# A change to a kernel

A Trainium2 kernel in Tile. Each change is traced through the code before it is run; then its result is given, and at the end why.

## The inputs

From the reference program:

~~~python
D_MODEL = 1024
BATCH = 1
SEQ = 512
DEPTH = 1
HEAD_DIM = 64
POOL_WINDOWS = (2, 4, 8, 16)
POOL_WIDTH = D_MODEL // 4
POOL_GROUP = POOL_WIDTH // len(POOL_WINDOWS)
RWKV_WIDTH = 3 * D_MODEL // 8
RWKV_HEADS = RWKV_WIDTH // HEAD_DIM
DECAY_LORA = 64
ICLR_LORA = 64
GATE_LORA = 128
VRES_LORA = 32
RWKV_GN_EPS = 64e-5
RWKV_COLS = 3 * RWKV_WIDTH + DECAY_LORA + ICLR_LORA + GATE_LORA
MLSTM_WIDTH = D_MODEL - POOL_WIDTH - RWKV_WIDTH
MLSTM_HEADS = MLSTM_WIDTH // HEAD_DIM
MLSTM_CONV = 4
MLSTM_CHUNK = 64
MLSTM_COLS = 4 * MLSTM_WIDTH + 2 * MLSTM_HEADS
D_MIX = POOL_WIDTH + RWKV_WIDTH + MLSTM_WIDTH
D_IN = POOL_WIDTH + RWKV_COLS + MLSTM_COLS
N_EXPERTS = 32
TOP_K = 4
D_FF = D_MODEL
SWIGLU_LIMIT = 7.0
SWIGLU_ALPHA = 1.702
MOE_BLOCK = 256
LN_EPS = 1e-5
DEEPNORM_ALPHA = (2 * DEPTH) ** 0.25
DEEPNORM_BETA = (8 * DEPTH) ** -0.25
kernel_name = 'hybrid_pool_rwkv7_mlstm_moe_deepnorm'
F32 = jnp.float32
~~~

The reference program's inputs, by name, type and shape:

~~~text
x: float32 [1, 512, 1024]
w_in: float32 [1, 1024, 3212]
pool_w: float32 [1, 4, 64, 64]
pool_scale: float32 [1, 256]
rwkv_mu: float32 [1, 1408]
rwkv_w0: float32 [1, 384]
rwkv_w2: float32 [1, 64, 384]
rwkv_a0: float32 [1, 384]
rwkv_a2: float32 [1, 64, 384]
rwkv_g2: float32 [1, 128, 384]
rwkv_kk_scale: float32 [1, 384]
rwkv_ka: float32 [1, 384]
rwkv_rk: float32 [1, 6, 64]
rwkv_lnx_g: float32 [1, 384]
rwkv_lnx_b: float32 [1, 384]
rwkv_v0: float32 [0, 384]
rwkv_v1: float32 [0, 1024, 32]
rwkv_v2: float32 [0, 32, 384]
mlstm_conv_w: float32 [1, 4, 768]
mlstm_conv_b: float32 [1, 768]
mlstm_b_i: float32 [1, 6]
mlstm_b_f: float32 [1, 6]
mlstm_norm_g: float32 [1, 384]
w_out: float32 [1, 1024, 1024]
ln1_g: float32 [1, 1024]
ln1_b: float32 [1, 1024]
router_w: float32 [1, 1024, 32]
router_b: float32 [1, 32]
w_gate_up: float32 [1, 32, 1024, 2048]
b_gate_up: float32 [1, 32, 2048]
w_down: float32 [1, 32, 1024, 1024]
b_down: float32 [1, 32, 1024]
ln2_g: float32 [1, 1024]
ln2_b: float32 [1, 1024]
~~~

## The kernel

This version passes the check below. Parts that the changes do not touch are left out, as marked.

~~~python
import math
from collections import deque
from contextlib import ExitStack
import numpy as np
import concourse.bass as bass
import concourse.tile as tile
from concourse import mybir
import concourse._compat as _compat
def _warn_once_fixed(msg, *args, **kwargs):
    kwargs.pop("level", None)
_compat.warn_once_per_call_stack = _warn_once_fixed
_compat.log.warn_once_per_call_stack = _warn_once_fixed
try:
    bass.log.warn_once_per_call_stack = _warn_once_fixed
except Exception:
    pass
F32 = mybir.dt.float32
F32R = mybir.dt.float32r
BF = mybir.dt.bfloat16
I32 = mybir.dt.int32
U32 = mybir.dt.uint32
AF = mybir.ActivationFunctionType
OP = mybir.AluOpType
AX = mybir.AxisListType
PSUM = bass.MemoryType.PSUM
DRAM = bass.MemoryType.DRAM
T, D, NT, NK = 512, 1024, 4, 8
NE, FF = 32, 1024
KAPPA = math.exp(-0.5)
ALPHA = 2.0 ** 0.25
CAP = 96
OB = 104
PADROWS = 128
CONST_W = {}
def _consts():
    P = np.arange(128)
# ... lines 37 to 43 left out
    sel = np.zeros((128, 128))
# ... lines 45 to 57 left out
    cols["iota32"] = np.tile(np.arange(32)[None], (128, 1))
    cols["iota96"] = np.tile(np.arange(CAP)[None], (128, 1))
# ... lines 60 to 74 left out
CONSTS, CAT = _consts()
PCOLS = [("mu", "rwkv_mu", 11), ("w0", "rwkv_w0", 3), ("a0", "rwkv_a0", 3), ("kks", "rwkv_kk_scale", 3), ("ka", "rwkv_ka", 3),
         ("rk", "rwkv_rk", 3), ("cw", "mlstm_conv_w", 24), ("cb", "mlstm_conv_b", 6), ("ps", "pool_scale", 2)]
PAT, NPR = {}, 0
# ... lines 79 to 81 left out
ORDER = [(1408, 0), (1536, 0), (640, 0), (256, 0), (1024, 0), (0, 0), (128, 0), (768, 1), (384, 1), (1152, 1), (1664, 0), (1792, 0),
         (896, 1), (512, 1), (1280, 1), (1920, 0), (2048, 0), (2944, 1), (2432, 1), (2688, 1), (2176, 0), (2304, 0)]
BLOCKS = [128 * q for q in range(19)] + [2432, 2688, 2944, 3212]
KEPT = "yq"
SLOTS = {k: (2064 if k in "tuws" else 2048, n) for k, n in dict(x=2, y=1, z=1, r=4, l=1, m=4, b=1, t=1, u=1, w=1, s=1, c=1, q=1, k=1).items()}
WC = 536
EARLY, LATE = (0, 1, 5, 6, 7), (2, 3, 4)
def _ring(n, early="rrrxxbrummmwstm", late="zkc", at=17):
    free, out = deque(early), []
    for i in range(n):
        if i == at:
            free.extendleft(late[::-1])
        out.append(free.popleft())
        free.append(out[-1])
    return out
RING = _ring(12 * NE + 16)
FIRST = 18
class Trunk:
    def __init__(self, ctx, tc, a):
        self.ctx, self.tc, self.nc, self.a = ctx, tc, tc.nc, a
    def setup(self):
        nc, tc, a = self.nc, self.tc, self.a
        self.cp = cp = self.ctx.enter_context(tc.tile_pool(name="const", bufs=1))
        self.dp = self.ctx.enter_context(tc.tile_pool(name="dram", bufs=1, space=DRAM))
        self.ident = cp.tile([128, 128], F32, name="ident")
        nc.gpsimd.dma_start(self.ident, a["consts"][:, 0:128])
        self.C = cp.tile([128, CONSTS.shape[1] - 128], F32, name="cst")
        self.c = {k: self.C[:, o - 128:o - 128 + n] for k, (o, n) in CAT.items() if k != "ident"}
        e = cp.tile([128, 2], F32, name="eps")
# ... lines 111 to 113 left out
        self.wd = self.dp.tile([6, T], F32, name="wd")
        self.tab = self.dp.tile([NE * 512, 2], F32, name="tab")
        self.hd = self.dp.tile([T + PADROWS, D], F32, name="hd")
        self.yd, self.yo = (self.dp.tile([T + PADROWS, D], F32, name=n) for n in ("yd", "yo"))
    def params(self):
        nc, a, cp = self.nc, self.a, self.sp
        self.pc = cp.tile([128, NPR], F32, name="pcol")
        nc.gpsimd.dma_start(self.pc, a["pcol"])
        nc.sync.dma_start(self.C, a["consts"][:, 128:])
        self.omm = cp.tile([128, 11], F32, name="omm")
        nc.vector.tensor_scalar(self.omm, self.col("mu", 0, 11), -1.0, 1.0, OP.mult, OP.add)
        self.half = cp.tile([128, 9], F32, name="half")
        for i, key in enumerate(("w0", "a0", "ka")):
            nc.vector.tensor_scalar(self.half[:, 3 * i:3 * i + 3], self.col(key, 0, 3), 0.5, None, OP.mult)
    def slot(self, tag, name, dt=F32):
        n, bufs = SLOTS[tag]
        return (self.kp if tag in KEPT else self.gp).tile([128, n], dt, name=name, tag=tag, bufs=bufs)
    def col(self, key, j, n=1):
        return self.pc[:, PAT[key] + j:PAT[key] + j + n]
    def bank(self, tag="ps"):
        return self.ps.tile([128, 512], F32, name=tag, tag=tag, bufs=4 if tag == "ps" else 2)
    def split(self, src, hi, lo, eng=None):
        nc = self.nc
        self.hi_ins = nc.scalar.activation(hi, src, AF.Copy)
        return (eng or nc.vector).tensor_tensor(lo, src, hi, OP.subtract)
    def wtiles(self, k, n):
        return [self.wp.tile([128, WC], dt, name=nm, tag=nm, bufs=self.wbufs[nm])[:, :k * n].rearrange("p (k c) -> p k c", k=k)
                for nm, dt in (("wraw", F32), ("whi", F32R), ("wlo", F32R))]
    def bcast(self, t, src, n):
        return self.nc.scalar.dma_start(t, bass.AP(tensor=src.tensor, offset=src.offset, ap=[[0, 128], [1, n]]))
    def load_x(self):
        nc = self.nc
        self.xhi = [self.slot("x", f"xhi{q}", F32R)[:, :2048].rearrange("p (k t) -> p k t", k=4) for q in range(2)]
        self.xlo = [self.slot("yz"[q], f"xlo{q}", F32R)[:, :2048].rearrange("p (k t) -> p k t", k=4) for q in range(2)]
        xs = [self.slot("tu"[q], f"xraw{q}")[:, :2048].rearrange("p (k t) -> p k t", k=4) for q in range(2)]
        for q in range(0, NK, 2):
            nc.sync.dma_start(xs[q // 4][:, q % 4:q % 4 + 2], self.a["xT"][128 * q:128 * q + 256].rearrange("(k p) t -> p k t", p=128))
            if q == 0:
                self.wq, self.at = deque(), 0
                self.load_next()
        for k in range(NK):
            self.split(xs[k // 4][:, k % 4], self.xhi[k // 4][:, k % 4], self.xlo[k // 4][:, k % 4], nc.gpsimd if k in (3, 6) else None)
    def load_w(self, c0, n, m, eng=None):
        src = self.a["w_in"][:, NK * c0:NK * (c0 + n)].rearrange("p (k c) -> p k c", k=NK)
        out = []
        for q in range(0, NK, m):
            raw, hi, lo = self.wtiles(m, n)
            self.nc.sync.dma_start(raw, src[:, q:q + m])
            self.split(raw, hi, lo, eng)
            out += [(hi[:, k], lo[:, k]) for k in range(m)]
        return out
    def load_next(self):
        if self.at < len(ORDER):
            c0, pool = ORDER[self.at]
            self.at += 1
            self.wq.append((c0, self.load_w(c0, 128 if c0 < 2432 else 268 if c0 == 2944 else 256, 4 if c0 < 2432 else 2, self.nc.gpsimd if pool else None)))
# ... lines 170 to 182 left out
    def ml_vo(self):
# ... lines 184 to 219 left out
        for i in range(NT):
            V = self.V1[:, i, :, 0:64]
            mean = self.sp.tile([128, 6], F32, name="vmean", bufs=2)
# ... lines 223 to 245 left out
    def ml_gates(self, gt):
        nc = self.nc
        bias = self.sp.tile([6, 2], F32, name="gbias")
# ... lines 249 to 287 left out
    def ml_decays(self):
        nc, QT = self.nc, self.gate_rows
        p = self.bank("pm")
        nc.tensor.matmul(p[:, 0:12], self.c["sel"][0:96], self.wl, start=True, stop=True)
        self.cdec = self.sp.tile([128, 3, 4], F32, name="cdec")
        nc.vector.tensor_copy(self.cdec, p[:, :12].rearrange("p (j i) -> p j i", j=3))
        p = self.bank("pm")
        for i in range(NT):
            nc.tensor.transpose(p[:, i * 128:i * 128 + 128], QT[:, i * 128:i * 128 + 128], self.ident)
        self.Q = self.sp.tile([128, 4, 4, 6], F32, name="Q")
        nc.vector.tensor_copy(self.Q, p.rearrange("p (i q r) -> p i q r", i=4, q=4)[:, :, :, 0:6])
    def ml_ready(self):
        self.ml_decays()
        self.bcast(self.lnxg, self.a["rwkv_lnx_g"], 384)
        nc = self.nc
        self.mlc = [self.slot(n, "mlc") for n in "cz"]
        self.Cb = [z[:, 1536:1926].rearrange("p (j v) -> p j v", j=3) for z in self.sqk]
        self.CF = self.sV1[:, 1560:1950].rearrange("p (j v) -> p j v", j=3)
        for z in self.sqk:
            nc.gpsimd.memset(z[:, 1536:1926], 0.0)
    def ml_scores(self, i):
# ... lines 309 to 312 left out
        DW = s[0][:, 0:768].rearrange("p (h t) -> p h t", h=6)
# ... lines 314 to 332 left out
    def ml_state(self, i, s, st):
        nc = self.nc
        t = slice(i * 128, i * 128 + 128)
        DW = s[0][:, 0:768].rearrange("p (h t) -> p h t", h=6)
# ... lines 337 to 368 left out
    def ml_out(self, i, s):
# ... lines 370 to 374 left out
        mrs = self.sp.tile([128, 4, 6], F32, name="mrs", bufs=2)
# ... lines 376 to 388 left out
    def rsqrt(self, y, v, eps, t):
        nc = self.nc
        i = nc.scalar.activation(y, v, AF.Sqrt, bias=self.eps[eps])
        if self.exp_ins is not None:
            self.after(i, self.exp_ins)
        nc.vector.reciprocal(y, y)
        nc.vector.scalar_tensor_tensor(t, v, eps, y, OP.add, OP.mult)
        nc.vector.scalar_tensor_tensor(t, t, -0.5, y, OP.mult, OP.mult)
        nc.vector.scalar_tensor_tensor(y, t, 1.5, y, OP.add, OP.mult)
    def head_norm(self, src, dst, eps):
        nc, sm = self.nc, self.sp
        st = sm.tile([128, 6, 6], F32, name="bst", bufs=2)
        mv = sm.tile([128, 6, 2], F32, name="bmv", bufs=2)
        rs = sm.tile([128, 4, 6], F32, name="brs", bufs=2)
        for h in range(6):
            nc.vector.bn_stats(st[:, h], src[:, h])
            nc.vector.bn_aggr(mv[:, h], st[:, h])
        self.rsqrt(rs[:, 1], mv[:, :, 1], eps, rs[:, 2])
        nc.vector.scalar_tensor_tensor(rs[:, 3], mv[:, :, 0], -1.0, rs[:, 1], OP.mult, OP.mult)
        for h in range(6):
            nc.scalar.activation(dst[:, h], src[:, h], AF.Identity, bias=rs[:, 3, h:h + 1], scale=rs[:, 1, h:h + 1])
    def pool(self):
# ... lines 411 to 417 left out
        for j in range(2):
# ... lines 419 to 423 left out
            for step in range(2 + 2 * j):
                rows = slice(64, 128) if step == 1 + 2 * j else slice(0, 128)
                s = tmp[:, 512 * (1 + step % 3):512 * (2 + step % 3)]
                nc.vector.tensor_copy(s[rows, 0:n], src[rows, 0:n])
                nc.vector.tensor_tensor(s[rows, n:], src[rows, n:], src[rows, :T - n], OP.add)
                if step == 2 * j:
                    low = s
                src = s
                n *= 2
            for rows, x in ((slice(0, 64), low), (slice(64, 128), s)):
                nc.vector.tensor_tensor(d[rows, 0:16], x[rows, 0:16], c["rc"][rows, 16 * j:16 * j + 16], OP.mult)
                nc.vector.tensor_tensor(d[rows, 0:16], d[rows, 0:16], u[rows, 0:16], OP.subtract)
                nc.vector.scalar_tensor_tensor(d[rows, 16:], x[rows, 16:], c["rp"][rows, j:j + 1], u[rows, 16:], OP.mult, OP.subtract)
            p = self.bank("pm")
            nc.tensor.matmul(p, bd[:, j], d, start=True, stop=True)
# ... lines 439 to 441 left out
    def shift_mix(self, p, j, dst):
        nc = self.nc
        first = nc.scalar.activation(dst, p, AF.Copy, scale=self.omm[:, j:j + 1])
        nc.vector.scalar_tensor_tensor(dst[:, 1:], p[:, :T - 1], self.col("mu", j), dst[:, 1:], OP.mult, OP.add)
        return first
    def rwkv_lora(self):
# ... lines 448 to 454 left out
        self.one = self.sp.tile([128, 4, 129], BF, name="one")
# ... lines 456 to 469 left out
        self.bon = self.sp.tile([128, NT, 3, 2], F32, name="bon")
        self.bonT = self.sp.tile([128, 512], F32, name="bonT")
        nc.gpsimd.memset(self.bonT, 0.0)
        self.Fs = self.sp.tile([128, 3, NT], F32, name="Fs")
# ... lines 474 to 483 left out
        self.Yp = [[sy[:, 1536 + 128 * i:1664 + 128 * i] for i in range(NT)],
                   [s[:, 1792:1920], s[:, 1920:2048], self.sp.tile([128, 128], F32, name="yp"), sm[1][:, 1920:2048]]]
    def rwkv_prep(self, j):
        nc, c = self.nc, self.c
        h = self.half
        def proj(n):
            return self.inproj_T(256 + {"r": 0, "k": 384, "v": 768}[n] + 128 * j, nc.gpsimd if j else None)
# ... lines 491 to 493 left out
        kt, at, bt, u = s1[:, 0:512], s1[:, 1548:2060], nr, kk
        v4 = lambda x: x.rearrange("p (i t) -> p i t", i=4)
        p = self.bank()
        nc.tensor.matmul(p, self.w2t[0:64, j * 128:(j + 1) * 128], self.wdad[0:64], start=True, stop=True)
# ... lines 498 to 502 left out
        mid = self.sp.tile([128, 4, 1], F32, name="mid", bufs=2)
# ... lines 504 to 537 left out
        def flip(src, dst, eng):
            p = self.bank()
            for i in range(NT):
                nc.tensor.transpose(p[:, i * 128:(i + 1) * 128], src[:, i * 128:(i + 1) * 128], self.ident)
            (nc.scalar.activation(dst, p.rearrange("p (i c) -> p i c", i=NT), AF.Copy) if eng else
             nc.vector.tensor_copy(dst, p.rearrange("p (i c) -> p i c", i=NT)))
# ... lines 544 to 559 left out
    def rwkv_scores(self, j, first=False):
# ... lines 561 to 565 left out
        if first:
            ps = [self.bank() for _ in range(2)]
            for i in range(NT):
                ti = slice(i * 128, i * 128 + 128)
                for hh in range(2):
                    rows = slice(64 * hh, 64 * hh + 64)
                    nc.tensor.matmul(ps[hh][:, ti], bt[rows, ti], at[rows, ti], start=True, stop=True)
            for i in range(NT):
                for hh in range(2):
                    nc.vector.tensor_tensor(self.M[i][0][:, 2 * j + hh], ps[hh][:, i * 128:i * 128 + 128], mk[:, 0], OP.mult)
            yield
        for i in range(NT):
            ti = slice(i * 128, i * 128 + 128)
            tm = self.sp.tile([128, 2, 2, 128], F32, name="mkv", tag="mkv", bufs=2)
            (mab, mrb), yrk = self.M[i], self.Yrk[i]
            for hh in range(2):
                hd = 2 * j + hh
                rows = slice(64 * hh, 64 * hh + 64)
                p = self.bank()
                for q in range(1 if first else 0, 4):
                    lh, rh = prods[q]
                    nc.tensor.matmul(p[:, 128 * q:128 * q + 128], lh[rows, ti], rh[rows, ti], start=True, stop=True)
                pq = p.rearrange("p (q t) -> p q t", q=4)
                if not first:
# ... lines 590 to 601 left out
    def rwkv_base(self):
# ... lines 603 to 605 left out
        pr = sb[0:96, 0:256]
        v24 = lambda x: x.rearrange("p (n t) -> p n t", n=24)
        dc, xtc, xc = sb[:, 1280:2048], v24(sb[:, 512:1280]), v24(sb[:, 1280:2048])
        md, xd = (self.dp.tile([128, 24, 32], F32, name=n) for n in ("md", "xd"))
        quad = lambda z: z.rearrange("(q s) n t -> q n s t", q=4)
        for i in range(NT):
            for q in range(4):
# ... lines 613 to 634 left out
    def after(self, ins, what, how=mybir.DependencyClass.NoSync):
        self.tc.add_manual_dep(ins.ins, what.ins.name, mybir.DependencyInfo(how, mybir.DependencyReason.DATA),
                               reason="storage")
# ... lines 638 to 670 left out
    def rwkv_inv(self, i):
        nc = self.nc
        put = nc.vector.tensor_copy
        X, XT, M, R = self.X[i], self.XT[i], self.M[i][0], self.R[i]
        xtc, xc = (z[:, 6 * i:6 * i + 6] for z in self.base_out)
        W = R.rearrange("p h c -> p (h c)").rearrange("p (k h c) -> p k h c", k=2, h=6)
        m = M.rearrange("p h t -> p (h t)")
        AT = m[:, 0:384].rearrange("p (j t) -> p j t", j=3)
        U = m[:, 384:768].rearrange("p (h v) -> p h v", h=6)
        YB = self.yb[:, 384 * i:384 * i + 384].rearrange("p (h v) -> p h v", h=6)
        q6 = lambda z, n=192: z[:, :n].rearrange("p (h s) -> p h s", h=6)
        YA = q6(self.yb[:, 1536 + 192 * i:]) if i < 2 else q6(self.ys[:, 192 * (i - 2):])
        halves = [(slice(b, b + 32), slice(b + 32, b + 64), YB[:, :, 0:32] if b else YA) for b in (0, 64)]
# ... lines 684 to 726 left out
    def rwkv_chain(self, i, st, w):
        nc = self.nc
        W, AT, U = w
        yrk = self.Yrk[i]
        if i == 0:
            U = W[:, 1]
# ... lines 733 to 752 left out
        py = self.bank()
        for j in range(3):
            if i:
                nc.tensor.matmul(py[:, j * 128:j * 128 + 128], self.rt[j][:, i * 128:i * 128 + 128], st[:, j], start=True, stop=False)
            for hh in range(2):
                h = 2 * j + hh
# ... lines 759 to 761 left out
    def rwkv_bonus(self):
        nc = self.nc
        for i in range(NT):
            b = self.Vt[:, i]
            bon = self.bon[:, i].rearrange("p j h -> p (j h)")
            d = nc.gpsimd.tensor_tensor(b.rearrange("p (h v) -> p h v", h=6), b.rearrange("p (h v) -> p h v", h=6),
                                    bon.unsqueeze(2).to_broadcast([128, 6, 64]), OP.mult)
            for x in self.x_ins.values():
                self.after(d, x)
            nc.gpsimd.tensor_tensor(b, b, self.lnxb, OP.add)
    def rwkv_post(self, i):
        nc = self.nc
        yf = self.Yrk[i]
        y = yf.rearrange("p (h v) -> p h v", h=6)
        self.head_norm(y, y, 64e-5)
        p = self.bank()
        nc.tensor.matmul(p[:, :384], self.gd[:, i * 128:(i + 1) * 128], self.g2t, start=True, stop=True)
        nc.vector.tensor_tensor(yf, yf, self.lnxg, OP.mult)
        nc.vector.tensor_tensor(yf, yf, self.Vt[:, i], OP.add)
        nc.vector.tensor_tensor(yf, yf, p[:, :384], OP.mult)
        return yf
    def prod3(self, o, x, w, first, last):
        nc = self.nc
        nc.tensor.matmul(o, x[0], w[0], start=first, stop=False)
        nc.tensor.matmul(o, x[0], w[1], start=False, stop=False)
        nc.tensor.matmul(o, x[1], w[0], start=False, stop=last)
    def out_weights(self):
        nc = self.nc
        w = [self.slot(n, f"wo{q}", F32R) for q, n in enumerate("xxbmmm")]
        self.mr = [self.slot(n, "mr", F32R)[:, :2048] for n in "ws"]
        at = [(z[:, 1024 * q:1024 * q + 512], z[:, 1024 * q + 512:1024 * q + 1024]) for z in w for q in range(2)]
        self.wo = [[None] * NK for _ in range(2)]
        for n, (z, k) in enumerate([(z, k) for ks in (EARLY, LATE) for z in range(2) for k in ks]):
            raw, hi, lo = (v[:, 0] for v in self.wtiles(1, 512)) if n < 4 else (self.wraw(), *at[n - 4])
            self.ring_ins = nc.sync.dma_start(raw, self.a["w_out"][k * 128:k * 128 + 128, 512 * z:512 * z + 512])
            self.split(raw, hi, lo, nc.gpsimd)
            self.after(self.hi_ins, self.xt_ins)
            self.wo[z][k] = (hi, lo)
    def wraw(self):
        return self.wp.tile([128, WC], F32, name="wraw", tag="wraw", bufs=self.wbufs["wraw"])[:, :512]
    def residual(self):
        nc = self.nc
        self.res = []
        for q in range(2):
            s = self.slot("yq"[q], f"res{q}")
            for j in range(2):
                r = s[:, j * 1024:j * 1024 + 1024]
                d = nc.sync.dma_start(r, self.a["x"][(2 * q + j) * 128:(2 * q + j + 1) * 128])
                self.after(d, self.inv_ins)
                self.res.append(r)
    def out_proj(self, i, y, ks):
        nc = self.nc
        t = slice(i * 128, i * 128 + 128)
        o, n = (0, 5) if ks is EARLY else (1280, 3)
        hi, lo = (self.mr[i % 2][:, o + 128 * n * q:o + 128 * n * (q + 1)].rearrange("p (k t) -> p k t", k=n) for q in range(2))
        if ks is EARLY:
            for k, src in ((0, self.Yp[0][i]), (1, self.Yp[1][i])):
                nc.scalar.activation(hi[:, k], src, AF.Copy)
# ... lines 820 to 825 left out
        for z in range(2):
            c = slice(512 * z, 512 * z + 512)
            p = self.bank()
            for q, k in enumerate(ks):
                self.prod3(p, [hi[:, q], lo[:, q]], self.wo[z][k], q == 0, q == n - 1)
            if ks is EARLY:
                nc.vector.scalar_tensor_tensor(r[:, c], r[:, c], ALPHA, p, OP.mult, OP.add)
            else:
                nc.vector.tensor_tensor(r[:, c], r[:, c], p, OP.add)
        if ks is LATE:
            self.mv[i] = self.ln_stats(self.sp, r)
    def norm_rows(self, i):
        self.ln_apply(self.res[i], self.mv[i], self.lng, self.lnb)
        self.nc.scalar.dma_start(self.hd[i * 128:i * 128 + 128], self.res[i])
    def norm_params(self):
        nc, sp = self.nc, self.sp
        z = sp.tile([128, 2, 2, 128], F32, name="mkv", tag="mkv", bufs=2).rearrange("p a b c -> p (a b c)")
# ... lines 843 to 845 left out
        self.i8 = sp.tile([128, NT, 8], U32, name="i8")
# ... lines 847 to 856 left out
        self.rb = self.sp.tile([128, NE], F32, name="rb")
# ... lines 858 to 863 left out
    def router_weights(self):
# ... lines 865 to 868 left out
        nc.vector.tensor_copy(col, p[:, 0:16])
        wide = lambda x: x.unsqueeze(2).to_broadcast([128, NK, NE])
        rwb = rwb.rearrange("p (k e) -> p k e", k=NK)
        nc.vector.tensor_tensor(rwb, self.rw, wide(col[:, 8:16]), OP.mult)
# ... lines 873 to 879 left out
    def bias_loads(self):
        nc, b, g = self.nc, self.a["b_down"], self.a["b_gate_up"]
        src = lambda q, w: bass.AP(tensor=g.tensor, offset=g.offset + 1024 * q, ap=[[2048, NE], [w, 1024 // w], [1, w]])
        self.braw = [self.wraw()[0:96] for _ in range(2)]
        for q in range(2):
# ... lines 885 to 892 left out
    def biases(self):
# ... lines 894 to 900 left out
        z = [s[:, 512 * q:512 * q + 512] for q in range(4)]
        self.b0, self.b2 = z[0:2], z[2:4]
        for n, raw in enumerate(self.graw):
            nc.scalar.activation(z[n], raw, AF.Copy)
# ... lines 905 to 908 left out
    def ln_stats(self, sm, r):
        nc = self.nc
        st = sm.tile([128, 2, 6], F32, name="lst", bufs=2)
        mv = sm.tile([128, 8], F32, name="lmv", bufs=4)
        for q in range(2):
            nc.vector.bn_stats(st[:, q], r[:, 512 * q:512 * q + 512])
        nc.vector.bn_aggr(mv[:, 0:2], st)
        self.rsqrt(mv[:, 3:4], mv[:, 1:2], 1e-5, mv[:, 4:5])
        nc.vector.scalar_tensor_tensor(mv[:, 5:6], mv[:, 0:1], -1.0, mv[:, 3:4], OP.mult, OP.mult)
        return mv
    def ln_apply(self, r, mv, g, b):
        nc = self.nc
        for q in range(2):
            c = slice(512 * q, 512 * q + 512)
            nc.scalar.activation(r[:, c], r[:, c], AF.Identity, bias=mv[:, 5:6], scale=mv[:, 3:4])
            nc.vector.tensor_tensor(r[:, c], r[:, c], g[:, c], OP.mult)
            nc.gpsimd.tensor_tensor(r[:, c], r[:, c], b[:, c], OP.add)
# ... lines 926 to 966 left out
    def route_rank(self, i, p):
        nc = self.nc
        pb = p[:, 256:256 + NE]
        for ii in range(i):
            nc.tensor.matmul(pb, self.onesb, self.mkb[:, ii], start=(ii == 0), stop=False)
        nc.tensor.matmul(pb, self.trib, self.mkb[:, i], start=(i == 0), stop=True)
        pos = self.pos[:, i:i + 1]
        nc.vector.scalar_tensor_tensor(pos, pb[:, 0:1], 1.0, self.mkb[:, i, 0:1], OP.add, OP.mult)
        nc.vector.tensor_scalar(self.P0[:, i], self.c["iota96"], 1.0, pos, OP.add, OP.is_equal)
        nc.vector.tensor_copy(self.pbs[:, i], pb)
    def route_counts(self):
        nc, cp = self.nc, self.cp
        p = self.tbank()
        for i in range(NT):
            nc.tensor.matmul(p[:, :NE], self.onesb, self.mkb[:, i], start=(i == 0), stop=(i == NT - 1))
        self.cnti = cp.tile([128, NE], I32, name="cnti")
        nc.vector.tensor_copy(self.cnti, p[:, :NE])
        self.mxi = cp.tile([128, 1], I32, name="mxi")
        mx = cp.tile([128, 1], F32, name="mx")
        nc.vector.reduce_max(mx, p[:, :NE], axis=AX.X)
        nc.vector.tensor_copy(self.mxi, mx)
    def route_slots(self):
        nc, c = self.nc, self.c
        z = self.slot("z", "S")
        self.S = z[:, 0:1536].rearrange("p (k s) -> p k s", k=16)
        flat = lambda x: x.rearrange("p i k -> p (i k)")
        wide = lambda x, m: flat(x).unsqueeze(2).to_broadcast([128, 16, m])
        oh, V = (x.rearrange("p i k e -> p (i k) e") for x in (self.oh, self.V))
        gate, dest = self.ro[:, 1], self.ro[:, 2]
# ... lines 996 to 1006 left out
    def route_table(self):
        nc = self.nc
        V = self.V.rearrange("p i k e -> p (i k) e")
        p = self.tbank()
        for k in range(16):
            nc.tensor.matmul(p[0:CAP, 0:64], self.S[:, k], V[:, k], start=(k == 0), stop=(k == 15))
        nc.vector.tensor_scalar(self.tt[:, 0:32], p[0:CAP, 0:32], self.c["pad"][0:CAP], None, OP.add)
        nc.vector.tensor_copy(self.tt[:, 32:64], p[0:CAP, 32:64])
    def out_init(self, i):
        nc = self.nc
        r = self.res[i]
        G = self.G[:, i]
# ... lines 1019 to 1022 left out
        GT = self.mw.tile([96, 128], F32R, name="GT", bufs=2)
# ... lines 1024 to 1030 left out
    def routing_setup(self):
        nc, sp, c = self.nc, self.sp, self.c
        self.onesb = self.cp.tile([128, 128], BF, name="onesb")
        nc.gpsimd.memset(self.onesb, 1.0)
        self.trib = self.cp.tile([128, 128], BF, name="trib")
        nc.vector.tensor_copy(self.trib, c["mask2"][:, 0:128])
        self.mkb = self.cp.tile([128, NT, NE], BF, name="mkb")
        self.ro = self.cp.tile([128, 3, NT, 4], F32, name="ro")
        z = self.Sb[0].rearrange("p j v -> p (j v)")
        for c0, n in ((0, 384), (384, 384), (768, 256)):
            nc.sync.dma_start(self.hd[T:T + PADROWS, c0:c0 + n], z[:, :n])
            nc.sync.dma_start(self.yd[:, c0:c0 + n].rearrange("(i p) c -> p i c", p=128), z[:, :n].unsqueeze(1).to_broadcast([128, NT + 1, n]))
    def tables(self):
        nc, cp, c = self.nc, self.cp, self.c
        self.gidx = cp.tile([CAP, NE], I32, name="gidx")
        self.sidx = cp.tile([128, 2, NE], I32, name="sidx")
        self.gate = cp.tile([128, 2, NE], F32, name="gate")
# ... lines 1048 to 1056 left out
    def moe_pools(self, ctx):
        tc = self.tc
        self.nchunk = 0
        self.mw = ctx.enter_context(tc.tile_pool(name="moe", bufs=1, reuse_waits="tile"))
        self.mps = ctx.enter_context(tc.tile_pool(name="mps", bufs=1, space=PSUM, reuse_waits="tile"))
    def chunk(self, dt=F32):
        tag = RING[self.nchunk]
        self.nchunk += 1
        return self.slot(tag, "wc", dt)[:, 0:2048], self.ring_ins if self.nchunk <= FIRST and tag != "r" else None
    def load(self, dst, src, gate):
        i = self.nc.sync.dma_start(dst, src)
        if gate is not None:
            self.after(i, gate)
    def load_gu(self, e):
        out = []
        for k in range(NK):
            w, gate = self.chunk()
            self.load(w, self.a["w_gate_up"][e, k * 128:(k + 1) * 128], gate)
            out.append(w)
        return out
    def load_dn(self, e):
        out = []
        for k in range(0, NK, 2):
            w, gate = self.chunk()
            self.load(w.rearrange("p (k c) -> p k c", k=2), self.a["w_down"][e, k * 128:(k + 2) * 128].rearrange("(k p) c -> p k c", p=128), gate)
            out += [w[:, 0:1024], w[:, 1024:2048]]
        return out
    def expert_gather(self, e):
        x = self.mw.tile([128, D], F32, name="xg", bufs=2)
        self.nc.gpsimd.indirect_dma_start(out=x[0:CAP], out_offset=None, in_=self.hd,
                                          in_offset=bass.IndirectOffsetOnAxis(ap=self.gidx[:, e:e + 1], axis=0))
        return x
    def tbank(self):
        return self.mps.tile([128, 512], F32, name="tr", tag="tr", bufs=3)
    def expert_xT(self, e, x):
        nc = self.nc
        xT = self.mw.tile([128, NK, CAP], F32, name="xT", bufs=2)
        for q in range(2):
            p = self.tbank()
            for k in range(4):
                nc.tensor.transpose(p[:, k * CAP:k * CAP + CAP], x[0:CAP, (4 * q + k) * 128:(4 * q + k) * 128 + 128], self.ident[0:CAP, 0:CAP])
            nc.scalar.activation(xT[:, 4 * q:4 * q + 4], p[:, :4 * CAP].rearrange("p (k t) -> p k t", k=4), AF.Copy)
        return xT, self.expert_sel(e)
    def expert_sel(self, e):
        sel = self.mw.tile([128, 2, 128], F32R, name="sel", bufs=2)
        self.nc.vector.tensor_scalar(sel[:, 0], self.c["bsel0"], 2.0 * e, None, OP.is_equal)
        self.nc.vector.tensor_scalar(sel[:, 1], self.c["bsel2"], 4.0 * e, None, OP.is_equal)
        return sel
    def first_xT(self):
        nc = self.nc
        sel = self.expert_sel(0)
        xT = self.mw.tile([128, NK, CAP], F32, name="xT", bufs=2)
        for tiles in ((0, 1), (2,), (3,)):
# ... lines 1110 to 1114 left out
            ps = [self.mps.tile([128, 512], F32, name=f"dn{2 * q}") if tiles[0] == 2 else self.tbank() for q in range(2)]
# ... lines 1116 to 1119 left out
            for q in range(2):
                o, p = xT[:, 4 * q:4 * q + 4], ps[q][:, :4 * CAP].rearrange("p (k t) -> p k t", k=4)
                if tiles[0] == 0:
                    nc.scalar.activation(o, p, AF.Copy)
                else:
                    nc.vector.tensor_tensor(o, p, o, OP.add)
        return xT, sel
    def gu(self, xT, sel):
        p = [self.mps.tile([128, 512], F32, name=f"gu{q}") for q in range(3)]
        mm = self.nc.tensor.matmul
        for q in range(2):
            mm(p[q], sel[:, 0], self.b0[q], start=True, stop=False)
            mm(p[2], sel[:, 1], self.b2[q], start=(q == 0), stop=False)
        return p
    def gu_mm(self, p, k, xT, w):
        mm = self.nc.tensor.matmul
        w4 = w.rearrange("p (s c f) -> p c s f", s=2, c=4)
        def low():
            for q in range(2):
                for h in range(2):
                    mm(p[q][64 * h:64 * h + 64], xT[:, k, 0:64], w[:, 1024 * q + 512 * h:1024 * q + 512 * h + 512], start=False, stop=(k == NK - 1))
        def high():
            for c in range(4):
                mm(p[2][32 * c:32 * c + 32], xT[:, k, 64:96], w4[:, c], start=False, stop=(k == NK - 1))
        for f in ((high, low) if k % 2 else (low, high)):
            f()
    def swiglu(self, p):
        nc = self.nc
        t = self.mw.tile([128, 2304], F32, name="glu")
        sg, ln, out = t[:, 0:768], t[:, 768:1536], t[:, 1536:2304]
        for o, n, g, l in ((0, 512, p[0], p[1]), (512, 256, p[2][:, 0:256], p[2][:, 256:512])):
            c = slice(o, o + n)
            nc.vector.tensor_scalar(out[:, c], g, 7.0, None, OP.min)
            nc.scalar.activation(sg[:, c], out[:, c], AF.Sigmoid, scale=1.702)
            nc.vector.tensor_scalar(ln[:, c], l, 7.0, -7.0, OP.min, OP.max)
            nc.vector.scalar_tensor_tensor(out[:, c], ln[:, c], 1.0, out[:, c], OP.add, OP.mult)
            nc.vector.tensor_tensor(out[:, c], out[:, c], sg[:, c], OP.mult)
        return out
    def swiglu_T(self, t):
        nc = self.nc
        aT = self.mw.tile([128, 6, 128], F32, name="aT")
        for z0, n in ((0, 4), (4, 2)):
            p = self.tbank()
            for z in range(n):
                nc.tensor.transpose(p[:, z * 128:z * 128 + 128], t[:, (z0 + z) * 128:(z0 + z) * 128 + 128], self.ident)
            nc.scalar.activation(aT[:, z0:z0 + n], p[:, 0:128 * n].rearrange("p (z t) -> p z t", z=n), AF.Copy)
        return aT
    def dn(self, e, aT, wd):
        nc, mm = self.nc, self.nc.tensor.matmul
        p0 = self.mps.tile([128, 512], F32, name="dn0")
        p2 = self.mps.tile([128, 512], F32, name="dn2")[:, 0:256]
        for k in range(NK):
            def low():
                for h in range(2):
                    mm(p0[64 * h:64 * h + 64], aT[:, k % 4, 64 * (k // 4):64 * (k // 4) + 64], wd[k][:, 512 * h:512 * h + 512], start=(k == 0), stop=(k == NK - 1))
            def high():
                for c in range(4):
                    mm(p2[32 * c:32 * c + 32], aT[:, 4 + k % 2, 32 * (k // 2):32 * (k // 2) + 32], wd[k][:, 256 * c:256 * c + 256], start=(k == 0), stop=(k == NK - 1))
            for f in ((high, low) if k % 2 else (low, high)):
                f()
        if e == NE - 1:
            his = []
            for g, p in enumerate((p0, p2)):
                hi, lo = self.slast[2 * g:2 * g + 2]
                his.append(nc.scalar.activation(hi, p, AF.Copy, scale=self.gate[:, g, e:e + 1]))
                nc.vector.scalar_tensor_tensor(lo, p, self.gate[:, g, e:e + 1], hi, OP.mult, OP.subtract)
            self.warm = self.mw.tile([128, 1], F32, name="warm")
            w = nc.scalar.activation(self.warm, self.eps[1e-5], AF.Sqrt)
            for h in his:
                self.after(w, h)
            return
        sts = []
        for g, p in enumerate((p0, p2)):
            n = 512 >> g
            o = self.mw.tile([128, n], F32, name=f"eo{g}")
            nc.scalar.activation(o, p, AF.Copy, scale=self.gate[:, g, e:e + 1])
            sts.append(nc.gpsimd.indirect_dma_start(out=self.yd.rearrange("t (c f) -> (t c) f", f=n),
                                                    out_offset=bass.IndirectOffsetOnAxis(ap=self.sidx[:, g, e:e + 1], axis=0),
                                                    in_=o, in_offset=None, compute_op=OP.add))
        self.tc.declare_no_dep(sts[1].ins, sts[0].ins, reason="rows of other slots")
        if self.added is not None:
            self.after(sts[1], self.added, mybir.DependencyClass.Sync)
        self.added = sts[0]
    def experts(self):
        xs, xT = {}, {0: self.first_xT()}
        wg, pend, self.added = self.load_gu(0), None, None
        self.route_slots()
        for e in range(NE):
            w = wg
            t, sel = xT.pop(e)
            p = self.gu(t, sel)
            for k in range(NK):
                self.gu_mm(p, k, t, w[k])
                if e == 0:
                    if k == 0:
                        self.route_counts()
                        self.route_table()
                        self.tables()
                        xs[1] = self.expert_gather(1)
                    elif k < 5:
                        self.out_init(k - 1)
                if k == 3:
                    if e + 1 < NE:
                        wg = self.load_gu(e + 1)
                    wd = self.load_dn(e)
                    if e + 2 < NE:
                        xs[e + 2] = self.expert_gather(e + 2)
                if k == (6 if e == 0 else 3) and e + 1 < NE:
                    xT[e + 1] = self.expert_xT(e + 1, xs.pop(e + 1))
            a = self.swiglu(p)
            if e == NE - 1:
                self.tail_setup()
                aT = self.swiglu_T(a)
            if pend:
                self.dn(*pend)
            if e == NE - 1:
                self.tail_rows()
            pend = (e, aT if e == NE - 1 else self.swiglu_T(a), wd)
        self.dn(*pend)
    def overflow(self):
        nc, tc = self.nc, self.tc
        sl = [self.chunk()[0] for _ in range(9)]
        self.ow = sl[:4]
        f = lambda n, o, w, rows=OB: sl[n][0:rows, o:o + w]
        k8 = lambda x: x.rearrange("p (k t) -> p k t", k=NK)
        self.ox, self.oxT, self.oact, self.oaT = f(4, 0, 1024), k8(f(4, 1024, NK * OB, 128)), f(5, 0, 1024), k8(f(5, 1024, NK * OB, 128))
        self.oo, self.osg, self.oln, self.obb = f(6, 0, 1024), f(6, 1024, 512), f(6, 1536, 512), f(7, 0, 2048, 1)
        self.otab = f(8, 0, 1024, NE).rearrange("p (s c) -> p s c", c=2)
        self.opay = f(8, 1024, 32, 128).rearrange("p (i k c) -> p i k c", i=NT, k=4)
        self.otb, self.oone = f(8, 1056, 2), f(8, 1064, OB, 1)
        self.oat = self.cp.tile([128, NT, 4], I32, name="oat")
        self.oti = self.cp.tile([OB, 1], I32, name="oti")
        self.ops = [self.mps.tile([128, 512], F32, name=n)[0:OB] for n in ("gu0", "gu1", "gu2", "dn0")]
        self.otr = [self.tbank() for _ in range(2)]
        self.nw = 0
        most = nc.values_load(self.mxi[0:1, 0:1], min_val=0, max_val=T)
        with tc.If(most > CAP):
            nc.vector.memset(self.oone, 1.0)
            self.overflow_table()
            with tc.For_i(0, NE, 1) as e:
                n = nc.values_load(self.cnti[0:1, bass.ds(e, 1)], min_val=0, max_val=T)
                for b in range((T - CAP) // OB):
                    with tc.If(n > CAP + b * OB):
                        self.overflow_block(e, CAP + b * OB)
            for i in range(NT):
                nc.sync.dma_start(self.ow[i][:, 0:1024], self.yo[i * 128:i * 128 + 128])
                nc.vector.tensor_tensor(self.res[i], self.res[i], self.ow[i][:, 0:1024], OP.add)
            nc.scalar.activation(self.warm, self.ow[3][:, 0:1], AF.Sqrt, bias=self.eps[1e-5], scale=0.0)
# ... lines 1268 to 1283 left out
    def overflow_block(self, e, s0):
# ... lines 1285 to 1291 left out
        def flip(src, dst):
            for q in range(2):
                p = self.otr[q]
                for k in range(4):
                    nc.tensor.transpose(p[:, k * OB:k * OB + OB], src[:, (4 * q + k) * 128:(4 * q + k) * 128 + 128], self.ident[0:OB, 0:OB])
                nc.vector.tensor_copy(dst[:, 4 * q:4 * q + 4], p[:, :4 * OB].rearrange("p (k t) -> p k t", k=4))
            return dst
        def product(xT, w, n, b):
            p = self.ops[:n // 512]
            for k in range(NK):
                wt = self.ow[self.nw % 4][:, :n]
                self.nw += 1
                nc.sync.dma_start(wt, w[de, k * 128:(k + 1) * 128].rearrange("o p c -> (o p) c"))
                for q in range(n // 512):
                    nc.tensor.matmul(p[q], xT[:, k], wt[:, 512 * q:512 * q + 512], start=(k == 0), stop=(b is None and k == NK - 1))
            if b is not None:
                for q in range(n // 512):
                    nc.tensor.matmul(p[q], one, b[:, 512 * q:512 * q + 512], start=False, stop=True)
            return p
        p = product(flip(x, self.oxT), a["w_gate_up"], 2 * D, bb)
# ... lines 1312 to 1325 left out
    def tail_setup(self):
# ... lines 1327 to 1330 left out
        tk = self.mw.tile([128, 2], F32, name="tk")
# ... lines 1332 to 1340 left out
    def tail_rows(self):
        nc = self.nc
        s = self.chunk()[0]
        self.g2, self.b2 = s[:, 0:1024], s[:, 1024:2048]
        for i in range(NT):
            d = nc.gpsimd.dma_start(self.res[i], self.yd[i * 128:i * 128 + 128], accum_op=OP.add)
            if i in (1, 2):
                t, src = ((self.g2, self.a["ln2_g"]), (self.b2, self.a["ln2_b"]))[i - 1]
                self.after(nc.gpsimd.dma_start(t, bass.AP(tensor=src.tensor, offset=src.offset, ap=[[0, 128], [1, D]])), d)
    def tail(self, out):
        nc, mm = self.nc, self.nc.tensor.matmul
        st = self.mw.tile([128, NT, 12], F32, name="tst")
        junk = self.junk
        hs = [slice(512 * q, 512 * q + 512) for q in range(2)]
        ps = []
        for i in range(NT):
            t = slice(128 * i, 128 * i + 128)
            ps.append([self.tbank() if n == "tr" else self.mps.tile([128, 512], F32, name=n) for n in (("gu0", "gu1"), ("gu2", "tr"), ("tr", "tr"), ("dn0", "dn2"))[i]])
            for q in range(2):
                p = ps[i][q]
                for z in range(2):
                    mm(p, self.P[q][:, t], self.slast[z], start=z == 0, stop=False)
                for x in range(2):
                    for z in range(2):
                        mm(p[:, 256 * x:256 * x + 256], self.P[2 + 2 * q + x][:, t], self.slast[2 + z], start=False, stop=x == z == 1)
        def add(i):
            r, col = self.res[i], lambda n: st[:, i, n:n + 1]
            for q, f in enumerate(hs):
                d = nc.vector.scalar_tensor_tensor(r[:, f], ps[i][q], 1.0, r[:, f], OP.mult, OP.add, accum_out=col(q))
                if self.added is not None:
                    self.after(d, self.added)
                self.added = d
            nc.vector.tensor_scalar(col(2), col(0), col(1), -1.0 / D, OP.add, OP.mult)
            for q, f in enumerate(hs):
                nc.scalar.activation(junk[:, 512 * q:512 * q + 512], r[:, f], AF.Square, bias=col(2), accum_out=col(3 + q))
        s = self.chunk()[0]
        xs = {i: s[:, 1024 * n:1024 * n + 1024] for n, i in enumerate((2,3))}
        def scales(i):
            r = self.res[i]
            if i in (2,3):
                for f in hs:
                    nc.vector.scalar_tensor_tensor(xs[i][:, f], r[:, f], st[:, i, 2:3], self.g2[:, f], OP.add, OP.mult)
            col = lambda n: st[:, i, n:n + 1]
            nc.vector.tensor_scalar(col(5), col(3), col(4), 1.0 / D, OP.add, OP.mult)
            self.rsqrt(col(6), col(5), 1e-5, col(7))
            if i not in (2,3):
                nc.vector.tensor_tensor(col(8), col(2), col(6), OP.mult)
        def apply(i):
            r, col = self.res[i], lambda n: st[:, i, n:n + 1]
            for q, f in enumerate(hs):
                if i in (2,3):
                    nc.vector.scalar_tensor_tensor(r[:, f], xs[i][:, f], col(6), self.b2[:, f], OP.mult, OP.add)
                else:
                    nc.scalar.activation(r[:, f], r[:, f], AF.Identity, bias=col(8), scale=col(6))
                    nc.vector.tensor_tensor(r[:, f], r[:, f], self.g2[:, f], OP.mult)
                    nc.gpsimd.tensor_tensor(r[:, f], r[:, f], self.b2[:, f], OP.add)
                nc.sync.dma_start(out[i * 128:i * 128 + 128, f], r[:, f])
        self.added = None
# ... lines 1399 to 1405 left out
def trunk(tc, a, out):
    nc = tc.nc
    with ExitStack() as ctx:
# ... lines 1409 to 1411 left out
        t.kp = ctx.enter_context(tc.tile_pool(name="kept", bufs=1))
        with ExitStack() as c0:
            t.gp = c0.enter_context(tc.tile_pool(name="gp", bufs=1))
            with ExitStack() as c1:
                t.wp = c1.enter_context(tc.tile_pool(name="wp", bufs=1))
                t.sp = c1.enter_context(tc.tile_pool(name="small", bufs=1))
                t.ps = c1.enter_context(tc.tile_pool(name="psum", bufs=1, space=PSUM))
# ... lines 1419 to 1464 left out
                for i in range(NT + 1):
# ... lines 1466 to 1474 left out
                    if 0 < i <= NT:
                        t.norm_rows(i - 1)
            with ExitStack() as c2:
                t.moe_pools(c2)
                t.experts()
# ... lines 1480 to 1482 left out
NAMES = ['x', 'pool_w', 'rwkv_w2', 'rwkv_a2', 'rwkv_g2', 'rwkv_lnx_g', 'rwkv_lnx_b', 'mlstm_b_i', 'mlstm_b_f', 'mlstm_norm_g',
         'w_out', 'ln1_g', 'ln1_b', 'router_w', 'router_b', 'w_gate_up', 'b_gate_up', 'w_down', 'b_down', 'ln2_g', 'ln2_b']
def arrays(inputs):
    get = lambda n: np.asarray(inputs[n])[0]
    out = {n: np.ascontiguousarray(get(n)) for n in NAMES}
    out["xT"] = np.ascontiguousarray(get("x").T)
    w = get("w_in").reshape(NK, 128, -1)
    out["w_in"] = np.concatenate([w[:, :, i:j].transpose(1, 0, 2).reshape(128, -1) for i, j in zip(BLOCKS, BLOCKS[1:])], 1)
    out["pcol"] = np.ascontiguousarray(np.concatenate([get(n).reshape(c, 128) for _, n, c in PCOLS]).T)
    out["consts"] = CONSTS
    return out
def kernel(**inputs):
    import concourse.bacc as bacc
    from concourse.bass_utils import run_bass_kernel_spmd
    nc = bacc.Bacc("TRN2", target_bir_lowering=False, num_devices=1)
    ins = arrays(inputs)
    args = {n: nc.dram_tensor(n, a.shape, mybir.dt.from_np(a.dtype), kind="ExternalInput").ap() for n, a in ins.items()}
    out = nc.dram_tensor("out", (T, D), F32, kind="ExternalOutput").ap()
    with tile.TileContext(nc) as tc:
        trunk(tc, args, out)
    r = run_bass_kernel_spmd(nc, [ins], core_ids=[0])
    return r.results[0]["out"].reshape(1, T, D)
~~~

## The check

Each version is built for the chip and then run in the instruction-level simulator with its race detector on. The run must end, and the outputs must be finite and agree with the reference within bounds. A version can fail by a data race, a semaphore race, a deadlock, NaN or inf, wrong values, a read of memory that it has not written, or a refusal by the build. The simulator fills memory that was never written with NaN and refuses most reads of bytes that still belong to an earlier tile. Tile gives a tile its slot at its first write; tiles of one tag take their slots in the order in which the code first writes them, while other ready work may be reordered; a deadlock over slots is found when the kernel is built.

## Change 1, to the kernel above

~~~diff
--- before.py
+++ after.py
@@ -1129,20 +1129,28 @@
         mm = self.nc.tensor.matmul
         for q in range(2):
             mm(p[q], sel[:, 0], self.b0[q], start=True, stop=False)
-            mm(p[2], sel[:, 1], self.b2[q], start=(q == 0), stop=False)
+            mm(p[2], sel[:, 1], self.b2[q], start=(q == 0), stop=(q == 1))
         return p
-    def gu_mm(self, p, k, xT, w):
+    def fill(self, e):
+        if e in (0, NE - 1):
+            return None
+        return self.nc.values_load(self.cnti[0:1, e:e + 1], engines=[mybir.EngineType.PE], min_val=0, max_val=T,
+                                   skip_runtime_bounds_check_because="a count of rows, which only decides a branch")
+    def past64(self, n, f):
+        if n is None:
+            f()
+        else:
+            with self.tc.If(n > 64):
+                f()
+    def gu_low(self, p, k, xT, w):
         mm = self.nc.tensor.matmul
+        for q in range(2):
+            for h in range(2):
+                mm(p[q][64 * h:64 * h + 64], xT[:, k, 0:64], w[:, 1024 * q + 512 * h:1024 * q + 512 * h + 512], start=False, stop=(k == NK - 1))
+    def gu_high(self, p, k, xT, w):
         w4 = w.rearrange("p (s c f) -> p c s f", s=2, c=4)
-        def low():
-            for q in range(2):
-                for h in range(2):
-                    mm(p[q][64 * h:64 * h + 64], xT[:, k, 0:64], w[:, 1024 * q + 512 * h:1024 * q + 512 * h + 512], start=False, stop=(k == NK - 1))
-        def high():
-            for c in range(4):
-                mm(p[2][32 * c:32 * c + 32], xT[:, k, 64:96], w4[:, c], start=False, stop=(k == NK - 1))
-        for f in ((high, low) if k % 2 else (low, high)):
-            f()
+        for c in range(4):
+            self.nc.tensor.matmul(p[2][32 * c:32 * c + 32], xT[:, k, 64:96], w4[:, c], start=False, stop=(k == NK - 1), skip_group_check=True)
     def swiglu(self, p):
         nc = self.nc
         t = self.mw.tile([128, 2304], F32, name="glu")
@@ -1164,19 +1172,20 @@
                 nc.tensor.transpose(p[:, z * 128:z * 128 + 128], t[:, (z0 + z) * 128:(z0 + z) * 128 + 128], self.ident)
             nc.scalar.activation(aT[:, z0:z0 + n], p[:, 0:128 * n].rearrange("p (z t) -> p z t", z=n), AF.Copy)
         return aT
-    def dn(self, e, aT, wd):
+    def dn(self, e, aT, wd, n):
         nc, mm = self.nc, self.nc.tensor.matmul
         p0 = self.mps.tile([128, 512], F32, name="dn0")
         p2 = self.mps.tile([128, 512], F32, name="dn2")[:, 0:256]
+        def high(k0):
+            for k in (k0, k0 + 1):
+                for c in range(4):
+                    mm(p2[32 * c:32 * c + 32], aT[:, 4 + k % 2, 32 * (k // 2):32 * (k // 2) + 32], wd[k][:, 256 * c:256 * c + 256],
+                       start=(k == 0), stop=(k == NK - 1), skip_group_check=True)
         for k in range(NK):
-            def low():
-                for h in range(2):
-                    mm(p0[64 * h:64 * h + 64], aT[:, k % 4, 64 * (k // 4):64 * (k // 4) + 64], wd[k][:, 512 * h:512 * h + 512], start=(k == 0), stop=(k == NK - 1))
-            def high():
-                for c in range(4):
-                    mm(p2[32 * c:32 * c + 32], aT[:, 4 + k % 2, 32 * (k // 2):32 * (k // 2) + 32], wd[k][:, 256 * c:256 * c + 256], start=(k == 0), stop=(k == NK - 1))
-            for f in ((high, low) if k % 2 else (low, high)):
-                f()
+            for h in range(2):
+                mm(p0[64 * h:64 * h + 64], aT[:, k % 4, 64 * (k // 4):64 * (k // 4) + 64], wd[k][:, 512 * h:512 * h + 512], start=(k == 0), stop=(k == NK - 1))
+            if k % 2:
+                self.past64(n, lambda: high(k - 1))
         if e == NE - 1:
             his = []
             for g, p in enumerate((p0, p2)):
@@ -1207,9 +1216,12 @@
         for e in range(NE):
             w = wg
             t, sel = xT.pop(e)
+            n = self.fill(e)
             p = self.gu(t, sel)
             for k in range(NK):
-                self.gu_mm(p, k, t, w[k])
+                self.gu_low(p, k, t, w[k])
+                if k % 2:
+                    self.past64(n, lambda: [self.gu_high(p, z, t, w[z]) for z in (k - 1, k)])
                 if e == 0:
                     if k == 0:
                         self.route_counts()
@@ -1234,7 +1246,7 @@
                 self.dn(*pend)
             if e == NE - 1:
                 self.tail_rows()
-            pend = (e, aT if e == NE - 1 else self.swiglu_T(a), wd)
+            pend = (e, aT if e == NE - 1 else self.swiglu_T(a), wd, n)
         self.dn(*pend)
     def overflow(self):
         nc, tc = self.nc, self.tc
~~~

### Trace

1. The diff, hunk by hunk.
- Hunk 1: in `gu`, the second bias matmul into `p[2]` (tile gu2) gets `stop=(q == 1)`. New `fill(e)` loads `self.cnti[0:1, e:e + 1]` into a PE register for e = 1..30. New `past64` wraps a block in `tc.If(n > 64)`. `gu_mm` splits into `gu_low` (gu0, gu1) and `gu_high` (gu2, `skip_group_check=True`).
- Hunk 2: `dn` takes `n`; the matmuls into `p2` (dn2) move into `high(k0)`, in pairs, under `past64`; the `p0` (dn0) matmuls stay unconditional.
- Hunk 3: `experts` calls `fill(e)` and runs `gu_high` for k - 1 and k under `past64` at odd k.
- Hunk 4: `pend` carries `n`.

2. Is `cnti` written before it is read? It is created and written in `route_counts` by `nc.vector.tensor_copy(self.cnti, p[:, :NE])`, called at e = 0, k = 0. `fill(0)` returns `None` on `if e in (0, NE - 1)` before touching the attribute. The first read is `fill(1)`, a whole expert later in program order, on the tile under the same name. Nothing rewrites `cnti` afterwards. The operand is an I32 tile of the SBUF const pool, the same one `overflow` already loads. The write comes first.

3. Do the lambdas capture the right values? `past64` calls `f()` at once on both paths, so `k`, `p`, `t`, `w` are those of the current trip. At k = 3 the `past64` call precedes `wg = self.load_gu(e + 1)`, and `w` was bound at the loop top. For k = 1, 3, 5, 7 the pairs are (0,1), (2,3), (4,5), (6,7): all eight chunks. In `dn`, `high(0)`, `high(2)`, `high(4)`, `high(6)` cover the same eight. `self.dn(*pend)` unpacks `(e, aT, wd, n)` in the order of the new signature, so dn(e) uses expert e's count although it is issued during trip e + 1. Two count registers are in use at a time.

4. Is gu2 right when the branch is taken? The bias matmuls are unconditional: q = 0 with `start=True`, q = 1 accumulating, both over the whole tile `p[2]`. The Trainium skill's page "PSUM — Partial Sum Buffer" states that the last-matmul flag has no effect on the written-bits; they stay set until the next first-matmul on that bank and quadrant. So `gu_high` with `start=False` adds onto the bias after the early stop. Whether accumulation after a stop is accepted is met by `skip_group_check=True`; what that flag does is not printed. Shapes are unchanged: `xT[:, k, 64:96]` gives 32 output partitions, `w4[:, c]` gives 2 x 256 columns.

5. Is gu2 defined when the branch is skipped? With n <= 64 the tile holds the bias alone, written on 128 partitions x 512 columns, and the group is closed by `stop=(q == 1)`. `swiglu` reads `p[2][:, 0:256]` and `p[2][:, 256:512]`, both written and finite. `out[:, 512:768]` and `aT[:, 4:6]` are finite. Slots 64..95 hold no token when n <= 64, so these values are unused by real rows.

6. Is dn2 right when the branch is taken? `high(0)` issues k = 0 with `start=True` for c = 0..3, each into its own quadrant `32 * c:32 * c + 32`, columns 0:256; k = 1..7 accumulate. All four blocks test the same `n`, so the group is run whole or not at all. dn0 is a separate tile, so its `start` clears nothing in dn2.

7. Is dn2 defined when the branch is skipped? Each call makes a new tile: `p2 = self.mps.tile([128, 512], F32, name="dn2")[:, 0:256]`. After the change its only writers sit inside `tc.If(n > 64)`. The reader stays outside: for g = 1, `nc.scalar.activation(o, p, AF.Copy, scale=self.gate[:, g, e:e + 1])`. Unlike gu2, no unconditional matmul seeds it. Trips by hand: dn(0) has n = None and writes all of dn2[:, 0:256]. dn(1) has a register; if cnti[1] <= 64, none of its 32 high matmuls runs and the activation reads the bank as dn(0) left it. dn(15) likewise reads what the last expert with more than 64 rows wrote. dn(31) has n = None and is complete.

8. How often is the branch skipped? T x TOP_K = 512 x 4 = 2048 assignments over 32 experts average exactly 64. For none of experts 1..30 to skip, they would need at least 30 x 65 = 1950 rows, leaving at most 98 for experts 0 and 31 together, with almost no spread among the thirty. With drawn router weights, roughly half the experts fall at or below 64. A skip is practically certain, and early.

9. What does that read meet? The pool `mps` has `bufs=1`, so every dn2 tile takes the same bank. The bytes are finite from dn(0) onward, which is what the exemption of e = 0 secures: no NaN arises. If the gate of an empty slot is zero the scattered rows are zeros; `tables` is partly left out, so the gate and `sidx` of empty slots are not traced. Arithmetic could therefore still come out right. The bytes, however, were last written under the previous dn2 tile, and the new tile has not written them in this run. The simulator refuses most reads of bytes that still belong to an earlier tile, this float copy's among them, and it does so at the read, whatever the gate holds.

10. Does the control flow deadlock or race? An `If` block is scheduled as one unit. Its matmuls need `w[k - 1]`, `w[k]`, `wd[..]`, `xT` and `aT`, all produced by instructions issued earlier. At k = 3 the block has consumed chunks 2 and 3 before the new loads are traced, so ring slots free no later than a pair of chunks behind the old order. dn2's first write now lies inside a block and needs the slot released by dn(e - 1)'s activation, which depends on nothing later: no cycle. The register is loaded on PE only and the blocks hold only PE instructions; how the builder treats waits across a skipped block is not printed, and the Trainium skill does not say.

11. Space: no tile is added or enlarged in SBUF or PSUM.

12. Weighing. Steps 2 to 6 close: gu2 is protected by its unconditional bias matmuls. A refusal at build over the PE-only branch, or a semaphore fault at a skipped block, is possible but rests on nothing printed. The finding of steps 7 to 9 follows from printed lines and holds on every schedule once one expert among 1..30 has 64 rows or fewer: the ScalarE copy in `dn` reads a dn2 tile that no executed instruction wrote. The version should build, run through expert 0, and stop at the first such expert with a read of PSUM that still holds an earlier tile's data.

Verdict before the run: it reads memory that it has not written, or goes out of bounds (chance of passing: 17 in 100).

### Result

The version read memory that it had not written, or went out of bounds.

~~~text
RuntimeError: Attempt to read data for psum tensor dn2_4104 (id: 261) accessed memory that's potentially conflicting with
  - dn2_3900 (line 1178, 
~~~

## Trying a fix

Step 7 found it, with step 9: line 1178 is the `p2` line, so dn2_4104 is a later call's tile and dn2_3900 an earlier one in the same bank. The message is cut there. One repair is to give dn2 an unconditional first write; chunk 0's matmuls supply it on TensorE itself.

~~~diff
--- before.py
+++ after.py
@@ -1177,14 +1177,16 @@
         p0 = self.mps.tile([128, 512], F32, name="dn0")
         p2 = self.mps.tile([128, 512], F32, name="dn2")[:, 0:256]
-        def high(k0):
-            for k in (k0, k0 + 1):
+        def high(ks):
+            for k in ks:
                 for c in range(4):
                     mm(p2[32 * c:32 * c + 32], aT[:, 4 + k % 2, 32 * (k // 2):32 * (k // 2) + 32], wd[k][:, 256 * c:256 * c + 256],
-                       start=(k == 0), stop=(k == NK - 1), skip_group_check=True)
+                       start=(k == 0), stop=(k in (0, NK - 1)), skip_group_check=True)
         for k in range(NK):
             for h in range(2):
                 mm(p0[64 * h:64 * h + 64], aT[:, k % 4, 64 * (k // 4):64 * (k // 4) + 64], wd[k][:, 512 * h:512 * h + 512], start=(k == 0), stop=(k == NK - 1))
-            if k % 2:
-                self.past64(n, lambda: high(k - 1))
+            if k == 0:
+                high((0,))
+            elif k % 2:
+                self.past64(n, lambda: high(range(max(1, k - 1), k + 1)))
         if e == NE - 1:
             his = []
~~~

Four unconditional matmuls write all 128 partitions and 256 columns of `p2`; chunks 1 to 7 stay behind the branch and accumulate as `gu_high` does on gu2. A skipped expert leaves a finite partial product in slots 64 to 95, which hold no token; that their scatter is harmless likely rests on left-out lines of `tables`. No tile is added. The main risk is a semaphore fault at skipped blocks that the first error hid. Chance of passing: 77 in 100.

The patched version passed the check.

The pass confirms that a closed, unconditional first write to each dn2 tile is enough; the patched version was not run on a chip. The fault is cured: the read meets bytes of its own tile. Given up: 4 of the 32 matmuls of `high` run for every expert, leaving 28 skippable. A memset of `p2` before the branch could keep all 32 skippable, untried. The harmless scatter was a guess at left-out lines; `stop` at chunk 0 was not tested alone.

## Why change 1 failed

The deciding rule is the simulator's, stated under "The check": most reads of bytes that still belong to an earlier tile are refused, finite or not, and this activation's was. Before the change `high` ran unconditionally, with `start=(k == 0)` on each new dn2 tile, so the activation read only bytes that its own tile had written.

On a chip the failing version would read an earlier expert's finite products from the bank. Harm depends on the gate and `sidx` of empty slots, set in left-out lines of `tables`; the patched version's pass, with partial products in those slots, suggests they are neutral, so likely only the checker objects (not run on a chip).

The trace in hindsight. Step 7 decided it, with step 9 supplying the rule; step 8's counts hold (2048 / 32 = 64, 30 x 65 = 1950, 98 left).

Step 7 has a clause that need not hold: "what the last expert with more than 64 rows wrote". Expert 0 writes dn2 whatever its count. The 32 high matmuls are right (8 x 4).

Step 5's "unused by real rows" and step 9's zero gate rested on left-out lines of `tables` and `route_slots`; step 8's "roughly half" was a guess. Step 9 is wrong to credit the exemption of e = 0 with keeping NaN out. `first_xT` takes a tile named dn2 before dn(0) and reads its columns 0:384, so the 256 columns that `dn` uses already held finite values. The exemption is needed because `cnti` does not exist yet when `fill(0)` is called.

The results settle the open points of steps 4 and 10 for the simulator: the build accepted `skip_group_check=True` and the PE-only branch, and the patched version ran without deadlock or race.

To carry over. When writes to a tile move under `tc.If`, check whether a reader outside the branch reads bytes of a freshly allocated tile whose only writers can all be skipped. Such a read meets the slot's earlier tile, or memory never written, unless every path first writes all the bytes that are read, as the unconditional bias matmuls do for gu2.
